# A change to a kernel

A Trainium2 kernel in Tile. Each change is traced through the code before it is run; then its result is given, and at the end why.

## The inputs

From the reference program:

~~~python
D_MODEL = 1024
BATCH = 1
SEQ = 1024
DEPTH = 1
MIX_WIDTH = D_MODEL
POOL_WIDTH = MIX_WIDTH // 2
POOL_WINDOWS = (2, 4, 8, 16)
N_POOL_GROUPS = len(POOL_WINDOWS)
POOL_GROUP_WIDTH = POOL_WIDTH // N_POOL_GROUPS
ATTN_WIDTH = MIX_WIDTH - POOL_WIDTH
HEAD_DIM = 64
N_HEADS = ATTN_WIDTH // HEAD_DIM
IN_WIDTH = POOL_WIDTH + 3 * ATTN_WIDTH + N_HEADS
D_FF = 4 * D_MODEL
BLOCK_Q = 128
LN_EPS = 1e-5
NEG_INF = -1e30
ALPHA = float((2.0 * DEPTH) ** 0.25)
BETA = float((8.0 * DEPTH) ** -0.25)
kernel_name = "hybrid_pool_fox_postnorm_trunk"
_drawn_inputs = setup_inputs
def setup_inputs(seed: int = 0) -> dict:
    key = jax.random.key(seed)
    ks = jax.random.split(key, 12)
    f32 = jnp.float32
    x = jax.random.normal(ks[0], (BATCH, SEQ, D_MODEL), f32)
    w_in = jax.random.normal(ks[1], (DEPTH, D_MODEL, IN_WIDTH), f32) * D_MODEL ** -0.5
    col_scale = np.ones((IN_WIDTH,), np.float32)
    col_scale[:POOL_WIDTH] = BETA
    col_scale[POOL_WIDTH + 2 * ATTN_WIDTH:POOL_WIDTH + 3 * ATTN_WIDTH] = BETA
    w_in = w_in * jnp.asarray(col_scale)
    b_f = 3.0 + 0.5 * jax.random.normal(ks[2], (DEPTH, N_HEADS), f32)
    pool_w = jax.random.normal(ks[3], (DEPTH, N_POOL_GROUPS, POOL_GROUP_WIDTH, POOL_GROUP_WIDTH), f32) * POOL_GROUP_WIDTH ** -0.5
    pool_scale = 1.0 + 0.1 * jax.random.normal(ks[4], (DEPTH, POOL_WIDTH), f32)
    w_out = jax.random.normal(ks[5], (DEPTH, MIX_WIDTH, D_MODEL), f32) * (MIX_WIDTH ** -0.5 * BETA)
    ln1_g = 1.0 + 0.05 * jax.random.normal(ks[6], (DEPTH, D_MODEL), f32)
    ln1_b = 0.02 * jax.random.normal(ks[7], (DEPTH, D_MODEL), f32)
    w_mlp1 = jax.random.normal(ks[8], (DEPTH, D_MODEL, D_FF), f32) * D_MODEL ** -0.5
    w_mlp2 = jax.random.normal(ks[9], (DEPTH, D_FF, D_MODEL), f32) * (D_FF ** -0.5 * BETA)
    ln2_g = 1.0 + 0.05 * jax.random.normal(ks[10], (DEPTH, D_MODEL), f32)
    ln2_b = 0.02 * jax.random.normal(ks[11], (DEPTH, D_MODEL), f32)
    return {"x": x, "w_in": w_in, "b_f": b_f, "pool_w": pool_w, "pool_scale": pool_scale,
            "w_out": w_out, "ln1_g": ln1_g, "ln1_b": ln1_b, "w_mlp1": w_mlp1,
            "w_mlp2": w_mlp2, "ln2_g": ln2_g, "ln2_b": ln2_b}
def setup_inputs(seed=0):
    import zlib
    import numpy as np
    out = dict(_drawn_inputs(seed))
    spreads = {}
    factors = {'b_f': 32.216, 'pool_scale': 3.062, 'ln1_b': 2.752, 'ln2_b': 2.835}
    for name, (base, spread) in spreads.items():
        noise = np.random.default_rng([zlib.crc32(name.encode()), seed]).standard_normal(out[name].shape)
        drawn = base * np.exp(spread * noise) if base else spread * noise
        out[name] = __import__('jax').numpy.asarray(drawn.astype(out[name].dtype))
    for name, factor in factors.items():
        out[name] = (out[name] * factor).astype(out[name].dtype)
    return out
~~~

## The kernel

This version passes the check below. Lines that stand in the diff are not repeated here, as marked.

~~~python
# ... lines 1 to 4 stand in the diff
from concourse import mybir
from concourse.masks import make_identity
from concourse._compat import with_exitstack
F32 = mybir.dt.float32
F32R = mybir.dt.float32r
BF16 = mybir.dt.bfloat16
AF = mybir.ActivationFunctionType
ALU = mybir.AluOpType
P = 128
S = 1024
D = 1024
NT = S // P
KT = D // P
NH = 8
HD = 64
NPAIR = NH // 2
NG = 4
FF = 4096
NF = FF // P
CH = 512
NCH = S // CH
VW = 260
ALPHA = float(2.0 ** 0.25)
# ... lines 28 to 34 stand in the diff
    nc = tc.nc
# ... lines 36 to 42 stand in the diff
        return sb.tile([P] + list(shape), dt, tag=tag, bufs=NBUF[tag], name=f"{tag}{uid[0]}")
    def small(shape, tag, dt=F32, bufs=1, pool=None):
        uid[0] += 1
        return (pool or sb).tile(list(shape), dt, tag=tag, bufs=bufs, name=f"{tag}_{uid[0]}")
    PBUF = {"s": 3, "pt": 2, "pv": 1, "mm": 2}
    CYCLE = ("s", "pt", "s", "mm", "s", "pt", "pv", "mm")
    rr = [0]
    def bank(tag=None):
        uid[0] += 1
        if tag is None:
            tag = CYCLE[rr[0] % 8]
            rr[0] += 1
        return ps.tile([P, CH], F32, tag=tag, bufs=PBUF[tag], name=f"{tag}{uid[0]}")
# ... lines 56 to 68 stand in the diff
        nc.tensor.matmul(dst, a[1], b[0], start=False, stop=last)
    ident = small([P, P], "ident")
    make_identity(nc, ident)
    identb = small([P, P], "identb", BF16)
    nc.vector.tensor_copy(identb, ident)
    maskb = small([P, P], "maskb", BF16)
    nc.gpsimd.memset(maskb, 0.0)
    nc.gpsimd.affine_select(
        out=maskb, in_=maskb, pattern=[[-1, P]], compare_op=ALU.is_ge,
        fill=MASK, base=0, channel_multiplier=1,
    )
    bf_sb = small([P, NH], "bf")
    ps_sb = small([P, NG], "psc")
    eps_sb = small([P, 1], "eps")
    nc.gpsimd.memset(eps_sb, EPS / 4)
    icnt = small([P, 16], "icnt")
    for i in range(15):
        nc.gpsimd.memset(icnt[:, i : i + 1], 1.0 / (i + 1))
# ... lines 87 to 94 stand in the diff
        for k in range(2):
            if c == 0 and kp == 0:
# ... lines 97 to 103 stand in the diff
    def load_wvf(kp):
        st = slot("S", [2, 2 * VW], F32)
        hi, lo = slot("A", [2, 2 * VW]), slot("A", [2, 2 * VW])
        wv.append((hi, lo))
        if kp:
            nc.sync.dma_start(st, wvf[kp])
        for k in range(2):
            pieces = [slice(0, VW), slice(VW, 2 * VW)] if kp == 0 and k == 0 else [slice(0, 2 * VW)]
            for c in pieces:
                if kp == 0:
                    nc.sync.dma_start(st[:, k, c], wvf[kp, :, k, c])
                split(hi[:, k, c], lo[:, k, c], st[:, k, c])
                yield
    V = [None] * NT
    z = small([P, NT, NH], "z")
    def vf_mm(t, half, dst, k):
        x = xs[t // 4, k]
        tok = slice((t % 4) * P, (t % 4 + 1) * P)
        cols = slice(half * VW, (half + 1) * VW)
        w = wv[k // 2]
# ... lines 124 to 130 stand in the diff
        nc.vector.tensor_tensor(vv[:, :, 1, :], sv, vv[:, :, 0, :].bitcast(F32), ALU.subtract)
        hs = slice(4 * half, 4 * half + 4)
        nc.vector.tensor_tensor(z[:, t, hs], src[:, 4 * HD : VW], bf_sb[:, hs], ALU.add)
    for kp in range(4):
        g = load_wvf(kp)
        if kp == 0:
            next(g)
        load_x(0, kp)
        for _ in g:
            pass
    nc.sync.dma_start(bf_sb, bf)
    nc.sync.dma_start(ps_sb, pscale)
    acc0 = []
    for t in range(4):
        acc0.append(tuple(bank()[:, 0:VW] for _ in range(2)))
    for k in range(KT):
        for t in range(4):
            for half in range(2):
                vf_mm(t, half, acc0[t][half], k)
    for t in range(4):
        for half in range(2):
            vf_out(t, half, acc0[t][half])
    for kp in range(4):
        load_x(1, kp)
    for t in range(4, NT):
        for half in range(2):
            b = bank()[:, 0:VW]
            for k in range(KT):
                vf_mm(t, half, b, k)
            vf_out(t, half, b)
    zf = z.rearrange("p t h -> p (t h)")
    NZ = NT * NH
    def gate():
        gt = slot("Q", [5, NZ], F32)
        az, e, r, q, a = (gt[:, i] for i in range(5))
        nc.vector.tensor_scalar(az, zf, -1.0, None, ALU.mult)
        nc.vector.tensor_tensor(az, az, zf, ALU.max)
        nc.scalar.activation(e, az, AF.Exp, scale=-1.0)
        nc.vector.tensor_scalar(r, e, 2.0, None, ALU.add)
        nc.vector.reciprocal(r, r)
        nc.vector.tensor_tensor(e, e, r, ALU.mult)
        nc.vector.tensor_tensor(q, e, e, ALU.mult)
        n = 10
        nc.vector.tensor_scalar(a, q, 1.0 / (2 * n + 1), 1.0 / (2 * n - 1), ALU.mult, ALU.add)
        for i in range(n - 2, -1, -1):
            nc.vector.tensor_tensor(a, a, q, ALU.mult)
            nc.vector.tensor_scalar(a, a, 1.0 / (2 * i + 1), None, ALU.add)
        nc.vector.tensor_tensor(a, a, e, ALU.mult)
        nc.vector.tensor_scalar(r, zf, 0.0, None, ALU.min)
        nc.vector.scalar_tensor_tensor(a, a, 2.0, r, ALU.mult, ALU.subtract)
        return a
    def gate_sum(a):
        ls = slot("Q", [S], F32)
        for c in range(NCH):
            lt = bank()
            for i in range(4):
                t = 4 * c + i
                nc.tensor.transpose(lt[0:NH, i * P : (i + 1) * P], a[:, t * NH : (t + 1) * NH], ident)
            nc.scalar.copy(ls[0:NH, c * CH : (c + 1) * CH], lt[0:NH])
        cs = slot("Q", [S], F32)
        nc.vector.tensor_tensor_scan(cs[0:NH], ls[0:NH], ls[0:NH], 0.0, ALU.add, ALU.bypass)
        nc.sync.dma_start(ncf_dram, cs[0:NH])
    neglog = gate()
    def proj(dst, c, w):
        for k in range(KT):
            x = xs[c, k]
            three(dst, (w[0][:, k], w[1][:, k]), (x[:, 0], x[:, 1]), k == 0, k == KT - 1)
            yield
    def run(gen):
        for _ in gen:
# ... lines 201 to 207 stand in the diff
            for _ in proj(dst, c, w):
                yield
            nc.scalar.copy(u[:, c * CH : (c + 1) * CH], dst)
        win = 2 << g
        cur = u
        sh = 1
        while sh < win:
            nxt = slot("Q", [S], F32)
            nc.vector.tensor_tensor(nxt[:, sh:], cur[:, sh:], cur[:, : S - sh], ALU.add)
            nc.vector.tensor_copy(nxt[:, :sh], cur[:, :sh])
            cur = nxt
            sh *= 2
        d = slot("Q", [S], F32)
        nc.vector.scalar_tensor_tensor(d[:, win - 1 :], cur[:, win - 1 :], 1.0 / win, u[:, win - 1 :], ALU.mult, ALU.subtract)
        nc.vector.tensor_tensor(d[:, : win - 1], cur[:, : win - 1], icnt[:, : win - 1], ALU.mult)
        nc.vector.tensor_tensor(d[:, : win - 1], d[:, : win - 1], u[:, : win - 1], ALU.subtract)
        dh, dl = slot(slots, [S]), slot(slots, [S])
        split(dh, dl, d)
        pooled[g] = (dh, dl)
        yield
# ... lines 228 to 234 stand in the diff
        for c in range(NCH):
            cs = slice(c * CH, (c + 1) * CH)
            dst = bank("mm" if g in LATE else None)
            three(dst, (pw[:, 0], pw[:, 1]), (dh[:, cs], dl[:, cs]), True, True)
            nc.scalar.activation(mx[:, cs], dst, AF.Copy, scale=ps_sb[:, g : g + 1])
        nc.sync.dma_start(mix_dram[:, :, g, :].rearrange("m p t -> p m t"), mx.rearrange("p (m t) -> p m t", m=4))
    for g in EARLY:
        run(pool_group(g, None, "A"))
        if g == EARLY[0]:
            gate_sum(neglog)
    QK = {}
    def qk_proj(p, tag=None):
# ... lines 247 to 253 stand in the diff
            for _ in proj(kp, c, w):
                yield
            nc.scalar.copy(KS[0][lo_, cs], kp[lo_])
# ... lines 257 to 263 stand in the diff
            qp = bank(tag)
            for _ in proj(qp, c, w):
                yield
            for e, r in ((0, lo_), (1, hi_)):
                nc.scalar.mul(Q1[e][r, cs], qp[r], sc)
                nc.vector.scalar_tensor_tensor(Q2[e][r, cs], qp[r], sc, Q1[e][r, cs].bitcast(F32), ALU.mult, ALU.subtract)
            for e, r, o in ((0, lo_, hi_), (1, hi_, lo_)):
                nc.vector.tensor_copy(Q1[e][o, cs], Q1[e][r, cs].bitcast(F32))
                nc.vector.tensor_copy(Q2[e][o, cs], Q2[e][r, cs].bitcast(F32))
    gate_rows, rsum = {}, {}
    def att_probs(p, e, m):
        KS, Q1, Q2 = (part[e] for part in QK[p])
        h = 2 * p + e
        if h not in gate_rows:
            gate_rows[h] = slot("A", [S], F32)
            rsum[h] = small([P, NT], "rsum", bufs=3)
            nc.sync.dma_start(gate_rows[h], ncf_dram[h : h + 1, :].to_broadcast([P, S]))
        nb = gate_rows[h]
        prob = []
        for i in (2 * m, 2 * m + 1):
            nk = (i + 1) * P
            n2 = nk if m % 2 else 256 * (m + 1)
            qs = slice(i * P, (i + 1) * P)
            pt = slot("A", [S], F32)
            top = BIG
            for a in range(0, nk, CH):
                b = min(n2, a + CH)
                diag = a <= i * P < b
                sp = bank("s")[:, : b - a]
                nc.tensor.matmul(sp, Q1[:, qs], KS[:, a:b], start=True, stop=False)
                nc.tensor.matmul(sp, Q2[:, qs], KS[:, a:b], start=False, stop=not diag)
                if diag:
                    nc.tensor.matmul(sp[:, i * P - a : (i + 1) * P - a], identb, maskb, start=False, stop=True)
                b = min(nk, b)
                nm = small([P, 1], "nm", bufs=8)
                nc.vector.tensor_tensor_reduce(pt[:, a:b], sp[:, : b - a], nb[:, a:b], -1.0, top, ALU.add, ALU.min, nm)
                top = nm
            nc.scalar.activation(pt[:, :nk], pt[:, :nk], AF.Exp, bias=nm, scale=-1.0, accum_out=rsum[h][:, i : i + 1])
            prob.append(pt)
        return prob
    def att_values(p, e, m, prob):
        h = 2 * p + e
        rows = slice(e * HD, (e + 1) * HD)
        orow = slice((1 - e) * HD, (2 - e) * HD)
        ov = bank("pv")[:, 0:256]
        def turned(jp):
            tp = bank("pt")
            tt = slot("A", [2, CH])
            if jp < m:
                blocks = [(jj * 256 + ii * P, 2 * jp + jj, ii) for jj in range(2) for ii in range(2)]
                ev = slice(0, CH)
            else:
                blocks = [(P, 2 * jp + 1, 1), (2 * P, 2 * jp, 0), (3 * P, 2 * jp, 1)]
                ev = slice(P, CH)
                nc.gpsimd.memset(tt[:, :, 0:P].bitcast(F32), 0.0)
            for col, j, ii in blocks:
                nc.tensor.transpose(tp[:, col : col + P], prob[ii][:, j * P : (j + 1) * P], ident)
            nc.scalar.copy(tt[:, 0, ev], tp[:, ev])
            nc.vector.tensor_tensor(tt[:, 1, ev], tp[:, ev], tt[:, 0, ev].bitcast(F32), ALU.subtract)
            return tt
        nxt = turned(0)
        for jp in range(m + 1):
            tt = nxt
            if jp < m:
                nxt = turned(jp + 1)
            fillstep()
            mov = ((0, 256), (256, CH)) if jp < m else ((256, CH), (0, 256))
            for s in range(2):
                for jj in range(2):
                    j = 2 * jp + jj
                    a, b = mov[jj]
                    nc.tensor.matmul(
# ... lines 336 to 342 stand in the diff
        if p == NPAIR - 1:
            row_scales(h, 2 * m, 2)
        elif m == 3:
            row_scales(h, 0, NT)
    def row_scales(h, i, n):
        ri = small([P, NT], "ri", bufs=2)
# ... lines 349 to 355 stand in the diff
    for _ in range(2 * KT):
        next(g0)
    pool_linear(EARLY[0], "A")
    run(g0)
    def last_fill():
        for g in LATE:
            yield from pool_group(g, "mm")
            pool_linear(g, "Q")
    fill = {"gen": iter(()), "credit": 0.0, "rate": 0.0}
    def fillstep():
        fill["credit"] += fill["rate"]
        while fill["credit"] >= 1.0:
            fill["credit"] -= 1.0
            next(fill["gen"], None)
    pend = None
    for p in range(NPAIR):
        if p + 1 < NPAIR:
            order = [(p, e, m) for e in range(2) for m in range(4)]
            gen, pieces, over = qk_proj(p + 1, "mm"), 4 * KT + 1, 28
        else:
            order = [(p, e, m) for m in range(4) for e in range(2)]
            gen, pieces, over = last_fill(), (2 * KT + 2) * len(LATE), 14
        fill.update(gen=gen, credit=0.0, rate=pieces / over)
        for unit in order:
            prob = att_probs(*unit)
            if pend is None:
                for g in EARLY[1:]:
                    pool_linear(g, "A")
            fillstep()
            if pend is not None:
                att_values(*pend)
# ... lines 387 to 409 stand in the diff
        def scaled(c):
            nc.vector.scalar_tensor_tensor(y[:, c], y[:, c], mv[:, 0:1], gam[:, c], ALU.subtract, ALU.mult)
        if by != "pool":
            scaled(cols[0])
        nc.vector.reciprocal(q, s)
        nc.vector.scalar_tensor_tensor(q, q, v, s, ALU.mult, ALU.add)
        nc.vector.reciprocal(r, q)
        if by != "pool":
            scaled(cols[1])
# ... lines 419 to 426 stand in the diff
            nc.scalar.activation(y, y, AF.Identity, scale=r, bias=n)
            nc.gpsimd.tensor_tensor(y, y, gam, ALU.mult)
        else:
            nc.scalar.mul(y, y, r)
# ... lines 431 to 453 stand in the diff
            mf = slot("S", [4, 256], F32)
            nc.sync.dma_start(mf, mix_dram[m, :, 4 * half : 4 * half + 4, :])
            if half:
                rb = slot("S", [NPAIR, 256], F32)
                for e in range(2):
                    rows = rin_dram[e::2, m * 256 : (m + 1) * 256].rearrange("(o p) t -> o p t", o=1)
                    nc.sync.dma_start(rb[e * HD : (e + 1) * HD], rows.to_broadcast([HD, NPAIR, 256]))
                nc.vector.tensor_tensor(mf, mf, rb, ALU.mult)
            hi, lo = slot("Q", [4, 256]), slot("Q", [4, 256])
            split(hi, lo, mf)
            mh.append((hi, lo))
        for t in (2 * m, 2 * m + 1):
# ... lines 466 to 530 stand in the diff
    import concourse.tile as _tile
    from concourse import mybir as _mybir
    from concourse.bass_utils import run_bass_kernel_spmd as _run
    a = {k: _np.asarray(v) for k, v in inputs.items()}
    x = a["x"].reshape(S, D)
    w_in = a["w_in"].reshape(D, 4 * CH + NH)
    wv = w_in[:, 3 * CH : 4 * CH]
    wf = w_in[:, 4 * CH :]
    vf = _np.concatenate([wv[:, :256], wf[:, :4], wv[:, 256:], wf[:, 4:]], axis=1)
    ops = [
        ("xT", x.T.reshape(4, 2, P, NCH, CH).transpose(3, 0, 2, 1, 4)),
        ("xn", x.reshape(NT, P, D)),
        ("wuqk", w_in[:, : 3 * CH].reshape(KT, P, 12, P).transpose(2, 1, 0, 3)),
        ("wvf", vf.reshape(4, 2, P, 2 * VW).transpose(0, 2, 1, 3)),
        ("bf", _np.broadcast_to(a["b_f"].reshape(1, NH), (P, NH))),
        ("poolw", a["pool_w"].reshape(NG, P, P).transpose(1, 0, 2)),
        ("pscale", a["pool_scale"].reshape(NG, P).T),
        ("wout", a["w_out"].reshape(KT, P, D)),
        ("g1", a["ln1_g"].reshape(1, D)),
        ("b1", a["ln1_b"].reshape(1, D)),
        ("w1", a["w_mlp1"].reshape(KT, P, NF, P).transpose(2, 1, 0, 3)),
        ("w2", a["w_mlp2"].reshape(NF, P, D)),
        ("g2", a["ln2_g"].reshape(1, D)),
        ("b2", a["ln2_b"].reshape(1, D)),
    ]
    nc = _bacc.Bacc("TRN2", target_bir_lowering=False, num_devices=1)
    arrays, args = {}, []
    for name, v in ops:
        v = _np.ascontiguousarray(v)
        arrays[f"in_{name}_dram"] = v
        args.append(nc.dram_tensor(f"in_{name}_dram", v.shape, _mybir.dt.from_np(v.dtype), kind="ExternalInput").ap())
    out = nc.dram_tensor("out_0_dram", (NT, P, D), F32, kind="ExternalOutput").ap()
    with _tile.TileContext(nc) as tc:
        trunk(tc, *args, out)
    r = _run(nc, [arrays], core_ids=[0])
    return r.results[0]["out_0_dram"].reshape(inputs["x"].shape)
~~~

## The check

Each version is built for the chip and then run in the instruction-level simulator with its race detector on. The run must end, and the outputs must be finite and agree with the reference within bounds. A version can fail by a data race, a semaphore race, a deadlock, NaN or inf, wrong values, a read of memory that it has not written, or a refusal by the build. The simulator fills memory that was never written with NaN and refuses most reads of bytes that still belong to an earlier tile. Tile gives a tile its slot at its first write; tiles of one tag take their slots in the order in which the code first writes them, while other ready work may be reordered; a deadlock over slots is found when the kernel is built.

## Change 1, to the kernel above

~~~diff
--- before.py
+++ after.py
@@ -1,4 +1,3 @@
-import math
 from contextlib import ExitStack
 import concourse.bass as bass
 import concourse.tile as tile
@@ -28,7 +27,6 @@
 EPS = 1e-5
 MASK = -1e30
 BIG = 3e38
-GF = 4
 EARLY, LATE = (3, 2, 1), (0,)
 @with_exitstack
 def trunk(ctx, tc, xT, xn, wuqk, wvf, bf, poolw, pscale, wout, g1, b1, w1, w2, g2, b2, out):
@@ -36,7 +34,7 @@
     sb = ctx.enter_context(tc.tile_pool(name="sb", bufs=1, reuse_waits="tile"))
     ps = ctx.enter_context(tc.tile_pool(name="ps", bufs=1, space=bass.MemoryType.PSUM))
     dr = ctx.enter_context(tc.tile_pool(name="dr", bufs=1, space=bass.MemoryType.DRAM))
-    NBUF = {"X": 16, "V": 8, "Q": 10, "A": 9, "W": 4, "S": 3}
+    NBUF = {"S": 3, "U": 2, "B": 14, "Q": 10, "A": 9}
     uid = [0]
     def slot(tag, shape, dt=F32R):
         uid[0] += 1
@@ -56,13 +54,12 @@
     def split(hi, lo, src):
         nc.scalar.copy(hi, src)
         nc.vector.tensor_tensor(lo, src, hi.bitcast(F32), ALU.subtract)
-    def load_split(tag, src, shape):
-        n = int(math.prod(shape))
-        st = slot("S", shape, F32)
+    def load_w(src):
+        st = slot("S", [KT, P], F32)
         nc.sync.dma_start(st, src)
-        hi, lo = slot(tag, shape), slot(tag, shape)
-        split(hi, lo, st)
-        return hi, lo
+        w = slot("B", [2, KT, P])
+        split(w[:, 0], w[:, 1], st)
+        return w[:, 0], w[:, 1]
     def three(dst, a, b, first, last):
         nc.tensor.matmul(dst, a[0], b[0], start=first, stop=False)
         nc.tensor.matmul(dst, a[0], b[1], start=False, stop=False)
@@ -87,8 +84,6 @@
     ncf_dram = dr.tile([NH, S], F32, name="ncf_dram")
     rin_dram = dr.tile([NH, S], F32, name="rin_dram")
     mix_dram = dr.tile([4, P, 8, 256], F32, name="mix_dram")
-    sm = tc.tile_pool(name="sm", bufs=1, side="right", reuse_waits="tile")
-    smp = sm.__enter__()
     xs = {}
     def load_x(c, kp):
         st = slot("Q" if c == 0 else "S", [2, CH], F32)
@@ -97,7 +92,9 @@
                 nc.sync.dma_start(st[:, k], xT[c, kp, :, k])
             elif k == 0:
                 nc.sync.dma_start(st, xT[c, kp])
-            t = slot("X", [2, CH])
+            if k == 0:
+                x = slot("B", [2, 2, CH])
+            t = x[:, k]
             split(t[:, 0], t[:, 1], st[:, k])
             xs[c, 2 * kp + k] = t
     wv = []
@@ -124,7 +121,8 @@
         three(dst, (x[:, 0, tok], x[:, 1, tok]), (w[0][:, k % 2, cols], w[1][:, k % 2, cols]), k == 0, k == KT - 1)
     def vf_out(t, half, src):
         if V[t] is None:
-            V[t] = slot("V", [NH, 2, HD])
+            v2 = slot("B", [2, NH, 2, HD])
+            V[t - t % 2], V[t - t % 2 + 1] = v2[:, 0], v2[:, 1]
         vv = V[t][:, 4 * half : 4 * half + 4]
         sv = src[:, 0 : 4 * HD].rearrange("p (h d) -> p h d", h=4)
         nc.scalar.copy(vv[:, :, 0, :], sv)
@@ -201,7 +199,7 @@
             pass
     pooled = {}
     def pool_group(g, tag=None, slots="Q"):
-        w = load_split("W", wuqk[g], [KT, P])
+        w = load_w(wuqk[g])
         u = slot(slots, [S], F32)
         for c in range(NCH):
             dst = bank(tag)
@@ -228,7 +226,7 @@
     def pool_linear(g, slots):
         st = slot("S", [P], F32)
         nc.sync.dma_start(st, poolw[:, g])
-        pw = small([P, 2, P], "pw", F32R, pool=smp)
+        pw = slot("U", [2, P])
         split(pw[:, 0], pw[:, 1], st)
         dh, dl = pooled[g]
         mx = slot(slots, [S], F32)
@@ -247,7 +245,7 @@
         KS, Q1, Q2 = zip(*([slot("Q", [S]) for _ in range(3)] for _ in range(2)))
         QK[p] = (KS, Q1, Q2)
         lo_, hi_ = slice(0, HD), slice(HD, P)
-        w = load_split("W", wuqk[2 * NPAIR + p], [KT, P])
+        w = load_w(wuqk[2 * NPAIR + p])
         for c in range(NCH):
             cs = slice(c * CH, (c + 1) * CH)
             kp = bank(tag)
@@ -257,7 +255,7 @@
             nc.scalar.copy(KS[1][hi_, cs], kp[hi_])
             nc.vector.tensor_tensor(KS[0][hi_, cs], kp[lo_], KS[0][lo_, cs].bitcast(F32), ALU.subtract)
             nc.vector.tensor_tensor(KS[1][lo_, cs], kp[hi_], KS[1][hi_, cs].bitcast(F32), ALU.subtract)
-        w = load_split("W", wuqk[NPAIR + p], [KT, P])
+        w = load_w(wuqk[NPAIR + p])
         sc = HD ** -0.5
         for c in range(NCH):
             cs = slice(c * CH, (c + 1) * CH)
@@ -336,7 +334,7 @@
                         ov, V[j][:, h].rearrange("p s d -> p (s d)"), tt[:, s, a:b],
                         start=(j == 0 and s == 0), stop=(j == 2 * m + 1 and s == 1),
                     )
-        mx = small([P, 256], "mx", bufs=2, pool=smp)
+        mx = slot("U", [256], F32)
         nc.scalar.copy(mx[rows], ov[orow])
         nc.vector.tensor_tensor(mx[rows], ov[rows], mx[rows], ALU.add)
         nc.sync.dma_start(mix_dram[m, rows, NG + p, :], mx[rows])
@@ -349,7 +347,7 @@
         nc.vector.reciprocal(ri[:, :n], rsum[h][:, i : i + n])
         tp = bank("pt")
         nc.tensor.transpose(tp[0:n, 0:P], ri[:, :n], ident)
-        row = small([NT, P], "row", bufs=2, pool=smp)
+        row = small([NT, P], "row")
         nc.scalar.copy(row[0:n], tp[0:n, 0:P])
         nc.sync.dma_start(rin_dram[h, i * P : (i + n) * P].rearrange("(i q) -> i q", q=P), row[0:n])
     g0 = qk_proj(0)
@@ -387,23 +385,31 @@
             pend = (*unit, prob)
         run(gen)
     att_values(*pend)
-    sm.__exit__(None, None, None)
-    wo = [load_split("X", wout[k], [D]) for k in range(KT)]
+    x1_dram = dr.tile([NT, P, D], F32, name="x1_dram")
+    hid_dram = dr.tile([NF // 2, P, 2, 7, CH], F32, name="hid_dram")
+    H = KT // 2
+    VI = {b: i for i, b in enumerate(("A12", "A11", "S1", "S2", "S3", "S4", "A22"))}
+    wo = []
+    for kp in range(KT // 2):
+        hi, lo = slot("B", [2, D]), slot("B", [2, D])
+        for k in range(2):
+            st = slot("S", [D], F32)
+            nc.sync.dma_start(st, wout[2 * kp + k])
+            split(hi[:, k], lo[:, k], st)
+            wo.append((hi[:, k], lo[:, k]))
     def load_row(tag, src):
         t = slot(tag, [D], F32)
         nc.sync.dma_start(t, src.to_broadcast([P, D]))
         return t
-    def norm(y, parts, gam, bet, res=None, store=None, by="vector"):
+    def norm(y, gam, bet, store, parts=(), res=None, by="vector"):
         cols = [slice(0, CH), slice(CH, D)]
         st = small([P, 4, 6], "bns", bufs=2)
         mv, rt = small([P, 2], "mv", bufs=2), small([P, 5], "rt", bufs=2)
-        for i, (c, part) in enumerate(parts):
-            if res is None:
-                nc.vector.tensor_tensor(y[:, c], y[:, c], part, ALU.add)
-            else:
-                nc.vector.scalar_tensor_tensor(y[:, c], res[:, c], ALPHA, part, ALU.mult, ALU.add)
+        for i, c in enumerate(cols):
+            if parts:
+                nc.vector.scalar_tensor_tensor(y[:, c], res[:, c], ALPHA, parts[i], ALU.mult, ALU.add)
             nc.vector.bn_stats(st[:, i], y[:, c])
-        nc.vector.bn_aggr(mv, st[:, : len(parts)])
+        nc.vector.bn_aggr(mv, st[:, :2])
         v, s, q, r, n = (rt[:, i : i + 1] for i in range(5))
         nc.scalar.activation(s, mv[:, 1:2], AF.Sqrt, bias=eps_sb, scale=0.25)
         nc.vector.tensor_scalar(v, mv[:, 1:2], EPS, 0.25, ALU.add, ALU.mult)
@@ -419,8 +425,7 @@
         if by == "vector":
             for c in cols:
                 nc.vector.scalar_tensor_tensor(y[:, c], y[:, c], r, bet[:, c], ALU.mult, ALU.add)
-                if store is not None:
-                    nc.sync.dma_start(store[:, c], y[:, c])
+                nc.sync.dma_start(store[:, c], y[:, c])
             return
         if by == "pool":
             nc.vector.tensor_scalar(n, mv[:, 0:1], r, -1.0, ALU.mult, ALU.mult)
@@ -431,23 +436,133 @@
         nc.gpsimd.tensor_tensor(y, y, bet, ALU.add)
         nc.sync.dma_start(store, y)
     gam, bet = load_row("Q", g1), load_row("Q", b1)
-    acc = []
-    x1T = {}
-    def x1_transposed(t):
-        c = t // 4
-        ts_ = slice((t % 4) * P, (t % 4 + 1) * P)
-        for kq in range(KT // 4):
+    A = {b: (slot("B", [H, CH]), slot("B", [H, CH])) for b in ("A11", "A12")}
+    R0, R1, A22, raw22 = {}, {}, {}, {}
+    def split_to(blk, j, src):
+        js = slice(j * P, (j + 1) * P)
+        hi, lo = (a[:, :, js] for a in A[blk])
+        split(hi, lo, src)
+    def x1_transposed(t, y):
+        j = t % 4
+        tps = []
+        for half in range(2):
             tp = bank()
             for k in range(4):
-                nc.tensor.transpose(tp[:, k * P : (k + 1) * P], acc[t][:, (4 * kq + k) * P : (4 * kq + k + 1) * P], ident)
-            for k2 in range(2):
-                kp = 2 * kq + k2
-                if (c, kp) not in x1T:
-                    x1T[c, kp] = (slot("VX"[c], [2, CH]), slot("VX"[c], [2, CH]))
-                hi, lo = (a[:, :, ts_] for a in x1T[c, kp])
-                src = tp[:, k2 * 256 : (k2 + 1) * 256].rearrange("p (k t) -> p k t", k=2)
-                nc.scalar.copy(hi, src)
-                nc.vector.tensor_tensor(lo, src, hi.bitcast(F32), ALU.subtract)
+                nc.tensor.transpose(tp[:, k * P : (k + 1) * P], y[:, (4 * half + k) * P : (4 * half + k + 1) * P], ident)
+            tps.append(tp.rearrange("p (k t) -> p k t", k=4))
+        if t < 4:
+            R0[j] = slot("A", [2, H, P], F32)
+            for half in range(2):
+                split_to(("A11", "A12")[half], j, tps[half])
+                nc.scalar.copy(R0[j][:, half], tps[half])
+            return
+        tag = "A" if j < 2 else "Q"
+        R1[j] = r = slot(tag, [2, H, P], F32)
+        if j % 2 == 0:
+            raw22[j // 2] = slot(tag, [2, H, P], F32)
+        A22[j] = a22 = raw22[j // 2][:, j % 2]
+        nc.scalar.copy(a22, tps[1])
+        nc.vector.tensor_tensor(r[:, 0], R0[j][:, 0], tps[0], ALU.subtract)
+        nc.vector.tensor_tensor(r[:, 1], tps[0], a22, ALU.subtract)
+        nc.vector.tensor_tensor(R0[j][:, 0], r[:, 1], R0[j][:, 0], ALU.subtract)
+        nc.gpsimd.tensor_tensor(R0[j][:, 1], R0[j][:, 1], R0[j][:, 0], ALU.add)
+    def product(dst, b, a, first):
+        for k in range(H):
+            for i, (x, y) in enumerate(((0, 0), (0, 1), (1, 0))):
+                nc.tensor.matmul(
+                    dst, b[x][:, k], A[a][y][:, k], start=first and k == 0 and i == 0,
+                    stop=k == H - 1 and i == 2, skip_group_check=not first,
+                )
+    class Unit:
+        def __init__(self, u):
+            self.u, self.v = u, {}
+        def load_f(self):
+            self.f = slot("S", [2, H, P], F32)
+            nc.sync.dma_start(self.f.rearrange("p b k f -> p (b k) f"), w1[2 * self.u])
+        def load_g(self, tag="S"):
+            self.g = slot(tag, [2, H, P], F32)
+            nc.sync.dma_start(self.g.rearrange("p b k f -> p (b k) f"), w1[2 * self.u + 1])
+        def keep(self, names, hi, lo, raw):
+            split(hi, lo, raw)
+            for i, name in enumerate(names):
+                self.v[name] = (hi[:, i], lo[:, i])
+        def split_f(self, tag="Q"):
+            if tag == "B":
+                w = slot("B", [2, 2, H, P])
+                hi, lo = w[:, 0], w[:, 1]
+            else:
+                hi, lo = slot(tag, [2, H, P]), slot(tag, [2, H, P])
+            self.keep(("B11", "B21"), hi, lo, self.f)
+        def sums(self, eng=None):
+            eng = eng or nc.vector
+            f, g = self.f, self.g
+            self.t2 = slot("U", [H, P], F32)
+            eng.tensor_tensor(f[:, 0], f[:, 0], g[:, 0], ALU.add)
+            eng.tensor_tensor(self.t2, g[:, 1], f[:, 0], ALU.add)
+            eng.tensor_tensor(f[:, 1], self.t2, f[:, 1], ALU.add)
+            eng.tensor_tensor(g[:, 0], g[:, 1], g[:, 0], ALU.add)
+        def split_t2(self):
+            v = slot("Q", [2, 1, H, P])
+            self.keep(("T2",), v[:, 0], v[:, 1], self.t2.rearrange("p (o k) f -> p o k f", o=1))
+        def split_t14(self):
+            self.keep(("T1", "T4"), slot("Q", [2, H, P]), slot("Q", [2, H, P]), self.f)
+        def split_t3b(self):
+            self.keep(("T3", "B22"), slot("Q", [2, H, P]), slot("Q", [2, H, P]), self.g)
+        def p1(self):
+            self.b1 = bank()
+            product(self.b1, self.v["B11"], "A11", True)
+            self.u1 = slot("U", [CH], F32)
+            nc.scalar.copy(self.u1, self.b1)
+        def p2(self):
+            b3 = bank()
+            product(b3, self.v["B21"], "A12", True)
+            self.ra = slot("A", [2, CH], F32)
+            nc.vector.tensor_tensor(self.ra[:, 1], b3, self.u1, ALU.add)
+        def p6(self):
+            product(self.b1, self.v["T2"], "S2", False)
+            self.cc = slot("Q", [2, CH], F32)
+            nc.scalar.copy(self.cc[:, 0], self.b1)
+        def p5(self):
+            self.b2 = bank()
+            product(self.b2, self.v["T1"], "S1", True)
+            nc.scalar.copy(self.cc[:, 1], self.b2)
+        def p7(self):
+            product(self.b1, self.v["T3"], "S3", False)
+            self.rb = slot("A", [2, CH], F32)
+            nc.vector.tensor_tensor(self.rb[:, 1], self.cc[:, 1], self.b1, ALU.subtract)
+        def p3(self):
+            product(self.b2, self.v["B22"], "S4", False)
+            nc.vector.tensor_tensor(self.ra[:, 0], self.b2, self.cc[:, 0], ALU.subtract)
+            nc.scalar.activation(self.ra, self.ra, AF.Relu)
+            nc.scalar.activation(self.ra, self.ra, AF.Square)
+        def p4(self):
+            product(self.b1, self.v["T4"], "A22", False)
+            nc.scalar.activation(self.rb[:, 0], self.b1, AF.Relu)
+            nc.scalar.activation(self.rb[:, 1], self.rb[:, 1], AF.Relu)
+            nc.scalar.activation(self.rb, self.rb, AF.Square)
+            ra, rb = self.ra, self.rb
+            self.sa, self.sb = slot("A", [2, CH], F32), slot("A", [2, CH], F32)
+            nc.vector.tensor_tensor(self.sb[:, 0], ra[:, 1], rb[:, 0], ALU.subtract)
+            nc.vector.tensor_tensor(self.sa[:, 0], rb[:, 0], rb[:, 1], ALU.subtract)
+        def sums_s(self):
+            nc.vector.tensor_tensor(self.sa[:, 1], self.sa[:, 0], self.ra[:, 1], ALU.subtract)
+            nc.vector.tensor_tensor(self.sb[:, 1], self.ra[:, 0], self.sa[:, 1], ALU.add)
+        def out(self, name, x):
+            n, i = x.shape[1], VI[name]
+            hi = slot("A", [n, CH])
+            nc.scalar.copy(hi, x)
+            nc.vector.tensor_tensor(x, x, hi.bitcast(F32), ALU.subtract)
+            nc.sync.dma_start(hid_dram[self.u, :, 0, i : i + n], hi.bitcast(F32))
+            nc.sync.dma_start(hid_dram[self.u, :, 1, i : i + n], x)
+        def out_r(self):
+            self.out("A12", self.ra)
+            self.out("A22", self.rb[:, 1:2])
+        def out_s(self):
+            self.out("S1", self.sa)
+            self.out("S3", self.sb)
+    NU = NF // 2
+    units = [Unit(u) for u in range(NU)]
+    last = None
     for m in range(4):
         mh = []
         for half in range(2):
@@ -466,65 +581,235 @@
             ts_ = slice((t % 2) * P, (t % 2 + 1) * P)
             xt = slot("A", [D], F32)
             nc.sync.dma_start(xt, xn[t])
-            if t >= 2:
-                x1_transposed(t - 2)
-            yp = [(slice(n * CH, (n + 1) * CH), bank()) for n in range(2)]
-            for ns, part in yp:
+            if t == NT - 1:
+                for un in units[:2]:
+                    un.load_f()
+                    un.split_f("B")
+                    if un.u == 0:
+                        un.load_g()
+                        un.sums(nc.gpsimd)
+            yp = [bank() for n in range(2)]
+            for n, part in enumerate(yp):
+                ns = slice(n * CH, (n + 1) * CH)
                 for k in range(KT):
                     a = mh[k // 4]
                     three(part, (a[0][:, k % 4, ts_], a[1][:, k % 4, ts_]), (wo[k][0][:, ns], wo[k][1][:, ns]), k == 0, k == KT - 1)
-            y = slot("A", [D], F32)
-            norm(y, yp, gam, bet, res=xt)
-            acc.append(y)
-    sm2 = ctx.enter_context(tc.tile_pool(name="sm2", bufs=1, side="right", reuse_waits="tile"))
-    class Hidden:
-        def __init__(self, f):
-            self.w = load_split("W", w1[f], [KT, P])
-            self.out = (slot("Q", [S]), slot("Q", [S]))
-        def chunk(self, c):
-            cs = slice(c * CH, (c + 1) * CH)
-            dst = bank()
-            for k in range(KT):
-                x = x1T[c, k // 2]
-                three(dst, (self.w[0][:, k], self.w[1][:, k]), (x[0][:, k % 2], x[1][:, k % 2]), k == 0, k == KT - 1)
-            r = small([P, CH], "relu", bufs=2, pool=sm2)
-            nc.scalar.activation(r, dst, AF.Relu)
-            nc.vector.tensor_tensor(r, r, r, ALU.mult)
-            split(self.out[0][:, cs], self.out[1][:, cs], r)
-    head = [Hidden(f) for f in range(2)]
-    head[0].chunk(0)
-    x1_transposed(NT - 2)
-    head[1].chunk(0)
-    x1_transposed(NT - 1)
-    def mlp1(f):
-        h = head[f] if f < 2 else Hidden(f)
-        for c in range(f < 2, NCH):
-            h.chunk(c)
-        return h.out
-    ng = NF // GF
-    for g in range(ng):
-        fs = range(g * GF, (g + 1) * GF)
-        hid = [mlp1(f) for f in fs]
-        wt = [load_split("X", w2[f], [D]) for f in fs]
-        if g == ng - 1:
-            gam, bet = load_row("W", g2), load_row("W", b2)
-        for t in range(NT):
-            ts_ = slice(t * P, (t + 1) * P)
-            last = g == ng - 1
-            cuts = [0, CH, D]
-            if last and t == NT - 1:
-                cuts.insert(2, D - CH // 2)
-            parts = [(slice(a, b), bank()[:, : b - a]) for a, b in zip(cuts, cuts[1:])]
-            y = acc[t]
-            for ns, part in parts:
-                for i in range(GF):
-                    three(part, (hid[i][0][:, ts_], hid[i][1][:, ts_]), (wt[i][0][:, ns], wt[i][1][:, ns]), i == 0, i == GF - 1)
-                if g == 0:
-                    nc.vector.scalar_tensor_tensor(y[:, ns], y[:, ns], ALPHA, part, ALU.mult, ALU.add)
-                elif not last:
-                    nc.vector.tensor_tensor(y[:, ns], y[:, ns], part, ALU.add)
-            if last:
-                norm(y, parts, gam, bet, store=out[t], by="pool" if t < NT - 2 else "both" if t < NT - 1 else "vector")
+            if last is not None:
+                x1_transposed(*last)
+            norm(xt, gam, bet, x1_dram[t], yp, xt)
+            last = (t, xt)
+    def block(name, src):
+        A[name] = (slot("B", [H, CH]), slot("B", [H, CH]))
+        for j in range(4):
+            split_to(name, j, src(j))
+    first, second, third = units[:3]
+    second.load_g("A")
+    for un in (first, second):
+        un.p1()
+        un.p2()
+    x1_transposed(*last)
+    block("S2", lambda j: R0[j][:, 0])
+    first.split_t2()
+    first.split_t14()
+    second.sums()
+    second.split_t2()
+    first.p6()
+    second.p6()
+    block("S1", lambda j: R1[j][:, 1])
+    block("S3", lambda j: R1[j][:, 0])
+    second.split_t14()
+    first.p5()
+    second.p5()
+    third.load_f()
+    block("S4", lambda j: R0[j][:, 1])
+    first.split_t3b()
+    block("A22", lambda j: A22[j])
+    second.split_t3b()
+    first.p7()
+    second.p7()
+    first.p3()
+    third.split_f()
+    third.load_g()
+    second.p3()
+    third.sums()
+    first.p4()
+    third.split_t2()
+    third.p1()
+    second.p4()
+    first.sums_s()
+    third.split_t14()
+    third.p2()
+    first.out_r()
+    units[3].load_f()
+    units[3].split_f()
+    third.p6()
+    first.out_s()
+    second.sums_s()
+    units[3].load_g()
+    third.split_t3b()
+    units[3].sums()
+    third.p5()
+    second.out_r()
+    units[3].split_t2()
+    VERSIONS = ("B11", "B21", "T2", "T1", "T3", "B22", "T4")
+    c0, c1 = slice(0, CH), slice(CH, D)
+    tt = nc.vector.tensor_tensor
+    y, k3s, t2b, rows = {}, {}, {}, {}
+    class Pair:
+        def __init__(self, u):
+            self.u, self.v = u, {}
+        def load_f(self):
+            self.f = slot("S", [2, CH], F32)
+            nc.sync.dma_start(self.f.rearrange("p b n -> p (b n)"), w2[2 * self.u])
+        def load_g(self):
+            self.g = slot("S", [2, CH], F32)
+            nc.sync.dma_start(self.g.rearrange("p b n -> p (b n)"), w2[2 * self.u + 1])
+        def put(self, name, hi, lo, raw):
+            self.v[name] = (hi, lo)
+            split(hi, lo, raw)
+        def split_b(self):
+            w = slot("B", [2, 2, CH])
+            self.put("B11", w[:, 0, 0], w[:, 0, 1], self.f[:, 0])
+            self.put("B21", w[:, 1, 0], w[:, 1, 1], self.g[:, 0])
+        def sums(self):
+            f, g = self.f, self.g
+            self.t2 = slot("U", [CH], F32)
+            tt(f[:, 0], f[:, 0], f[:, 1], ALU.add)
+            tt(self.t2, g[:, 1], f[:, 0], ALU.add)
+            tt(g[:, 0], self.t2, g[:, 0], ALU.add)
+            tt(f[:, 1], g[:, 1], f[:, 1], ALU.add)
+        def split_t2(self):
+            i = self.u % 4
+            if self.u in (0, 2):
+                t2b[i // 2] = slot("B", [2, 2, CH])
+            w = t2b[i // 2][:, i % 2]
+            self.put("T2", w[:, 0], w[:, 1], self.t2)
+        def both(self, names, raw):
+            w = slot("B", [2, 2, CH])
+            split(w[:, 0], w[:, 1], raw)
+            for i, name in enumerate(names):
+                self.v[name] = (w[:, 0, i], w[:, 1, i])
+        def split_t13(self):
+            self.both(("T1", "T3"), self.f)
+        def split_t4b(self):
+            self.both(("T4", "B22"), self.g)
+    pairs = [Pair(u) for u in range(NU)]
+    nh = [0]
+    NS = NU + 3
+    class Step:
+        def __init__(self, s):
+            self.s, self.q = s, s % 4
+            self.us = [u for u in range(s - 3, s + 1) if 0 <= u < NU]
+            self.first, self.final = s < 4, s >= NS - 4
+            self.h = {}
+        def load(self, names):
+            n, i = len(names), VI[names[0]]
+            per = 2 // n * 2 if n == 1 else 2
+            qs = slice(self.q * P, (self.q + 1) * P)
+            for a in range(0, len(self.us), per):
+                h = slot("Q" if nh[0] % 11 < 8 else "A", [per, 2, n, P])
+                nh[0] += 1
+                for e, u in enumerate(self.us[a : a + per]):
+                    nc.sync.dma_start(h[:, e].bitcast(F32), hid_dram[u, :, :, i : i + n, qs])
+                    for k, name in enumerate(names):
+                        self.h[u, name] = h[:, e, :, k]
+        def load_y(self):
+            for t in (self.q, self.q + 4):
+                y[t] = slot("Q" if self.q == 0 else "A", [D], F32)
+                nc.sync.dma_start(y[t], x1_dram[t])
+        def prod(self, dst, a, b, first, last=True):
+            for u in self.us:
+                h, w = self.h[u, a], pairs[u].v[b]
+                for j, (p_, q_) in enumerate(((0, 0), (0, 1), (1, 0))):
+                    nc.tensor.matmul(
+                        dst, h[:, p_], w[q_], start=first and u == self.us[0] and j == 0,
+                        stop=last and u == self.us[-1] and j == 2, skip_group_check=not first,
+                    )
+        def into(self, second, c, src, fresh, op=ALU.add):
+            dst = y[self.q + 4 * second][:, c]
+            if fresh and self.first:
+                nc.vector.scalar_tensor_tensor(dst, dst, ALPHA, src, ALU.mult, op)
+            else:
+                tt(dst, dst, src, op)
+        def p1(self):
+            self.k1 = bank("s")
+            self.prod(self.k1, "A11", "B11", True)
+            self.into(0, c0, self.k1, True)
+        def p2(self):
+            if self.first:
+                k3s[self.q] = bank("pt" if self.q < 2 else "mm")
+            self.prod(k3s[self.q], "A12", "B21", self.first, self.final)
+            if self.final:
+                self.into(0, c0, k3s[self.q], False)
+        def p6(self):
+            self.prod(self.k1, "S2", "T2", False)
+            self.into(0, c1, self.k1, True, ALU.subtract)
+        def p5(self):
+            self.k2 = bank("pv")
+            self.prod(self.k2, "S1", "T1", True)
+            self.into(1, c1, self.k2, True)
+        def p7(self):
+            self.prod(self.k1, "S3", "T3", False)
+            self.into(1, c1, self.k1, False, ALU.subtract)
+        def p3(self):
+            self.prod(self.k2, "S4", "B22", False)
+            self.into(0, c1, self.k2, False)
+            if self.final:
+                norm(y[self.q], *rows["gb"], out[self.q], by="both" if self.s == NS - 1 else "pool")
+        def p4(self):
+            self.prod(self.k1, "A22", "T4", False)
+            self.into(1, c0, self.k1, True)
+            if self.final:
+                norm(y[self.q + 4], *rows["gb"], out[self.q + 4], by="vector" if self.s == NS - 1 else "pool")
+    steps = [Step(s) for s in range(NS)]
+    chain = units[2:] + steps
+    after = {}
+    def at(i, place, *fns):
+        after.setdefault((i, place), []).extend(fns)
+    for i, x in enumerate(chain):
+        if isinstance(x, Unit):
+            if x.u >= 4:
+                at(i - 1, 0, x.load_f)
+                at(i - 1, 2, x.load_g)
+                at(i - 1, 3, x.split_f)
+                at(i - 1, 4, x.sums)
+                at(i - 1, 6, x.split_t2)
+            if x.u >= 3:
+                at(i, 1, x.split_t14)
+                at(i, 4, x.split_t3b)
+            at(i + 1, 7, x.sums_s)
+            at(i + 2, 1, x.out_r)
+            at(i + 2, 2, x.out_s)
+        else:
+            if x.s < NU:
+                p = pairs[x.s]
+                at(i - 1, 0, p.load_f)
+                at(i - 1, 2, p.load_g)
+                at(i - 1, 3, p.split_b)
+                at(i - 1, 4, p.sums)
+                at(i - 1, 5, p.split_t2)
+                at(i, 2, p.split_t13)
+                at(i, 6, p.split_t4b)
+            if x.first:
+                at(i - 1, 4, x.load_y)
+            at(i - 1, 5, lambda x=x: x.load(("A12", "A11")))
+            at(i, 0, lambda x=x: x.load(("S1", "S2")))
+            at(i, 2, lambda x=x: x.load(("S3", "S4")))
+            at(i, 4, lambda x=x: x.load(("A22",)))
+            if x.s == NS - 4:
+                at(i - 1, 6, lambda: rows.update(gb=(load_row("S", g2), load_row("S", b2))))
+    at(1, 1, second.out_s)
+    def places(i, n):
+        for f in after.pop((i, n), ()):
+            f()
+    for i in range(1, len(chain) + 1):
+        cur, prev = chain[i] if i < len(chain) else None, chain[i - 1]
+        places(i, 0)
+        for n, (x, f) in enumerate(((cur, "p1"), (prev, "p7"), (cur, "p2"), (prev, "p3"), (cur, "p6"), (prev, "p4"), (cur, "p5"))):
+            if x:
+                getattr(x, f)()
+            places(i, n + 1)
+    assert not after, after.keys()
 def kernel(**inputs):
     import numpy as _np
     import concourse.bacc as _bacc
~~~

### Trace

1. Hunks in order.
- `math` and `GF` go.
- `NBUF`: X, V and W merge into B (14 slots), U (2 slots) is new.
- `load_w`: one B tile `[2, KT, P]`.
- Pool `sm` goes; `pw` and `mx` move to U; `row` drops to one buffer.
- `load_x`: one B tile per `kp`. `vf_out`: one B tile per two `t`.
- `wo`: two B tiles per `kp`. New `x1_dram` and `hid_dram`.
- `norm` is reworked and always stores.
- `x1_transposed`, `product`, `Unit`: seven-product MLP1 using B, Q, A, S, U and cycled banks.
- `Pair`, `Step`, `chain`: seven-product MLP2 with fixed banks.

2. SBUF per partition. B 14×8 = 112 KiB, Q 40, A 9×4160 B = 37440 B, S 3×4160 B = 12480 B, U 2×2 KiB: 209664 B. Smalls: ident 512, identb and maskb 512, z 256, row 512, and about 1000 B of padded scalars: about 212400 B. The Trainium skill (SBUF — State Buffer) gives about 208 KiB usable, 212992 B. The old total was X 64 + V 32 + W 16 = 112 KiB, plus `smp` (1024 + 2048 + 1024 = 4096 B, equal to U). New growth is `row`, 512 B. The margin is a few hundred bytes; it fits narrowly.

3. Attention phase. B holds x 8, V 4, weights 2: 14. `vf_out` t=0 sets V[0] and V[1]; t=1 finds `V[1]` set. `wo` first writes come after x and V have been read, so they only wait. U: `pw` and `mx` are short-lived, and their readers need no further U slot.

4. Algebra of MLP1. R0 = (A11, A12); r0 = A11−A21 = S3; r1 = A21−A22 = S1; R0[0] = S1−A11 = S2; R0[1] = A12+S2 = S4.
With f0 = B11, f1 = B21, g0 = B12, g1 = B22: T1 = B11+B12, T2 = B22+T1, T4 = T2+B21, T3 = B22+B12.
- `ra[1]` = A12B21 + A11B11 = C11.
- cc0 = A11B11 + S2T2, b2 = S1T1 + S4B22, `ra[0]` = b2 − cc0. The A21 terms are T1−T2+B22 = 0. The A22 terms are −T1−B22+T2 = 0. The A11 terms are −B22−B11+T2 = B12. The A12 term is B22. This is C12.
- After p7, b1 has A11(B11−T2+T3) = 0, A21(T2−T3) = A21B11, and −A22T2. `rb[1]` = cc1 − b1 = A21B12 + A22B22 = C22.
- After p4, b1 = A21B11 + A22B21 = C21.
The names match `VI`: `ra` = (A12, A11), `sa` = (S1, S2), `sb` = (S3, S4). `split_f` copies `f` before `sums` overwrites it.

5. Algebra of MLP2. `p1` adds only k1 = A11B11 and `p2` adds k3 to the top-left block. `p6` computes `ALPHA*y − k1`, and `p3` adds k2: C12. `p5` adds k2 and `p7` subtracts k1: C22. `p4` adds k1: C21. Each of the four blocks has one `fresh` call. Quarter q=0 runs steps 0, 4, 8, 12, 16, covering units 0, 1–4, 5–8, 9–12, 13–15: all 16. Step 18 covers unit 15 only. `t2b[i//2]` is rewritten by `pairs[4]` after step 3's p6, the last reader of pair 0's T2; Tile orders that write.

6. Does accumulation survive the reads in between? `b1` is read, then extended with `start=False`. The Trainium skill (PSUM — Partial Sum Buffer) states that the written-bits stay set until the next `first_mm` on that bank and that a synchronised read within a group is allowed. Each tile owns its bank, so the additions land. The refusal risk lies in `skip_group_check`, passed on every continuation.

7. PSUM slots in the unit phase. Calls to `bank()` before it: 8+8 in V, 2+2+2+2 for pools and `gate_sum`, 4 in `qk_proj(0)`, 6 in `pool_linear`: 34. The m loop adds 16+14: 64, index 0.
Unit 0: b1 s, b3 pt. Unit 1: b1 s, b3 mm. Transposes of t=7: s, pt. b2 of unit 0: pv. b2 of unit 1: mm (index 7). Unit 2: b1 s, b3 pt, b2 s (index 10). Live in s at that point: both earlier b1 tiles ended at p4, so there is room.
Unit 3: b1 mm, b3 s, b2 pt. Unit 4: b1 pv, b3 mm, b2 s. Unit 5: pt, s, mm. Unit 6: s, pt, pv. Unit 7: mm, s, pt. Unit 8: s, mm, s. The period is 8 units.
Each pv holder ends before the next request (unit 4's p4 runs in unit 5's trip; unit 6's p5 comes later). At most three banks are live. Unit 15 repeats unit 7: b1 mm, b2 pt. `k3s[0]` takes the other pt slot. `k3s[1]` comes after unit 15's p3. In the steps, k3s fills pt and mm, k1 uses two of three s slots, and k2 is freed at p3 before the next p5. No cycle.

8. B slots. During t=7: wo 8, A11/A12 4, two unit weights 2: 14. After wo: A11/A12 4 + five blocks 10 = 14, but unit weights end at p2 before `block("A22")`. In the transition, `pairs[0].split_b` follows unit 15's p2, so A11/A12 are free; split_b, t2b, split_t13 take three of four slots. `split_t4b` follows unit 15's p4, when all are free. Steady state: t2b 2, split_b 4 (the new one follows `cur` p2, which ended pair s−3), t13 4, t4b 4 (after prev p4): 14. `split_t13` follows prev p7. It closes exactly.

9. A slots in the m loop. At t=7: R0 4, R1[0..1] 2, raw22[0] 1, xt6 and xt7: 9. xt6 is freed by its transposes; `load_g("A")` takes that slot. `first.p2` then needs `ra` in A. Live: R0 4, R1 2, raw22, xt7, `second.g`: 9. `ra` waits until xt7 is transposed. Those transposes need s and pt banks: b3 of unit 0 holds one pt slot, the other pt slot is free, and s has a third slot. They take a new slot in Q (j=3), not in A. Tile may reorder ready work across tags, but tags order first writes: pt order is b3, then the transpose, and both get slots. xt7 frees; `first.ra` proceeds. `second.ra` needs another slot. R0 is last read in `block("S4")`, R1 in S1/S3, which need only B and no later A write. `second.u1` waits on U behind `first.t2`, which `split_t2` frees via Q. R1[0] frees after S1 and S3, whose B slots exist once wo is released. The chain resolves through reordering.

10. U and Q. U order: t2(0), u1(0), u1(1), t2(1). Each release depends on work with free slots, as step 9 shows. In the steps, Q holds y 2 + h, A holds y 6 + h; live h stays near 2+2+2+1 plus the next loads, against 8+3. Rows in S: 2 from step 14's trip, beside `pairs[15]` f and g; `load_row` follows at place 6 and its second tile waits until `split_t13` in step 15, while p3 needs gam later. No cycle.

11. DRAM order. `hid_dram` for unit u is written at trip i+2; step 0 reads only unit 0. Step 15 reads unit 15, written at step 1. `h[:, e].bitcast(F32)` avoids a casting DMA on sync. For n=1, `per` = 4, shape 4 KiB; unwritten entries are never read. Whether a float32r operand written by DMA is accepted, the Trainium skill does not say. GpSimd touches SBUF only.

12. Weighing. No certain fault appears. The riskiest points are the A-slot squeeze in step 9, closed by `x1_transposed(*last)` writing to Q for j≥2, the narrow SBUF margin, and the DMA-written float32r tiles. The hi/lo splits keep the error small. The forecast is a pass, with deadlock the next most likely.

Verdict before the run: it passes the check (chance of passing: 66 in 100).

### Result

The version deadlocked.

~~~text
DeadlockException: Deadlock detected!
Tile A900_4704 (needed by I-4705, InstTensorCopy from kernel.py::553) is waiting for a slot of tag 'A' of pool 'sb' (bufs=9); all of that tag's slots are held by A849_4375, A853_4405, A883_4570, A884_4584, A889_4642, A890_4643, A894_4679, A895_4680, A899_4702.
Tile S960_5078 (needed by I-5079, InstDMACopy from kernel.py::481) is waiting for a slot of tag 'S' of pool 'sb' (bufs=3); all of that tag's slots are held by S924_4829, S937_4926, S947_4981.
Tile Q952_5017 (needed by I-5019, InstTensorCopy from kernel.py::55) is waiting for a slot of tag 'Q' of pool 'sb' (bufs=10); all of that tag's slots are held by Q896_4685, Q897_4686, Q905_4732, Q919_4801, Q920_4802, Q932_4886, Q942_4953, Q943_4954, Q950_4998, Q951_4999.
Tile U954_5021 (needed by I-5023, InstTensorTensor from kernel.py::501) is waiting for a slot of tag 'U' of pool 'sb' (bufs=2); all of that tag's slots are held by U918_4799, U939_4941.
Tile s971_5135 (needed by I-5136, InstMatmult from kernel.py::472) is waiting for a slot of tag 's' of pool 'ps' (bufs=3); all of that tag's slots are held by s892_4649, s925_4831, s959_5062.
If the tiles on a line above must be live at the same time, raise bufs= for their tag or give some of them another tag.
  line 848, in kernel: with _tile.TileContext(nc) as tc:
~~~

## Trying a fix

The first line of the message is the root. `A900_4704` is the first `hi` of `first.out_r()`. Counting names from `A849`, `first.ra`, the nine holders are: `A849` and `A853`, both `ra`; `A883` and `A884`, both `rb`; `A889`, `A890`, `A894` and `A895`, the `sa` and `sb` of both units; and `A899`, `third.ra`. The change calls `second.p4()` and `third.p2()` before `first.out_r()`, so eight tiles plus one fill A, while none of the first two units' results can leave without a tenth tile. The S, Q, U and s waits stand behind this. A repair must let one unit drain before the other takes `sa` and `sb`. More buffers would not fit the narrow SBUF margin; in the chain each unit already drains before the next `p4`, so only this start needs mending.

~~~diff
--- before.py
+++ after.py
@@ -636,9 +636,9 @@
     third.split_t2()
     third.p1()
+    first.sums_s()
+    first.out_r()
     second.p4()
-    first.sums_s()
     third.split_t14()
     third.p2()
-    first.out_r()
     units[3].load_f()
     units[3].split_f()
~~~

Six A tiles are live after `first.p4()`. The two `hi` tiles make eight, and their stores free four. Then `second.p4()` gives six, `third.ra` seven, and `first.out_s()` nine. `first.sums_s()` still reads `ra` before `out_r` overwrites it. In the later chain A stays within nine slots, and the loads of MLP2 span at most ten of their eleven slots. What remains is a fault in values, races or float32r handling that the build never reached. A pass is likelier. Chance of passing: 80 in 100.

The patched version stopped with an error in the simulator.

~~~text
RuntimeError: Attempt to read from psum tensor mm1284_7135 but that data is in the middle of an accumulation group. 
~~~

### A second try, on top of the first

The slot deadlock is gone and a fault that it hid shows. Counting names on from `U918`, `mm1284_7135` is `k3s[3]`, taken in step 3 and first read in step 15 by `self.into(0, c0, k3s[self.q], False)`. The change's `p2` calls `prod` with `self.first, self.final`. In step 3 `start` opens the group but `last` is false, so no matmul stops it. Steps 7, 11 and 15 pass `skip_group_check=not first`, true; the stop of step 15 therefore likely does not close the checked group, and the read is refused. Tiles `k1`, `k2` and `b1` stop in their checked product, continue unchecked and are read before this point without refusal. The repair stops the checked product of `k3s` likewise; all four tiles share the call. The Trainium skill (PSUM — Partial Sum Buffer) says that the stop flag leaves the written-bits, so sums continue.

~~~diff
--- before.py
+++ after.py
@@ -739,5 +739,5 @@
             if self.first:
                 k3s[self.q] = bank("pt" if self.q < 2 else "mm")
-            self.prod(k3s[self.q], "A12", "B21", self.first, self.final)
+            self.prod(k3s[self.q], "A12", "B21", self.first)
             if self.final:
                 self.into(0, c0, k3s[self.q], False)
~~~

Steps 0 to 3 now close the four groups in their checked products, and later steps add with `start=False`, as `k1` and `k2` do. Each `k3s` tile keeps its bank until its final read, so nothing clears its bits in between. No slot is added. The simulator had already reached step 15, which leaves the last four steps, the final norm and the comparison of values. Wrong values are the main risk left, and a pass is likely. Chance of passing: 88 in 100.

The patched version passed the check.

The run confirms both edits together: the build orders the instructions and the values agree. It was not run on a chip. The reorder cures the deadlock and gives up nothing of the change. The second edit alters only a `stop` flag: the sums are the same, and it quiets the check. The first try's "A repair must let one unit drain" is false: `first.out_r()` between `second.p4()` and `third.p2()` would meet eight holders and find the ninth slot free.

## Why change 1 failed

Tile decides the deadlock: tiles of one tag are first written in code order, and a slot returns only after its tile's last reader. Before the change the MLP kept `y` in A and its hidden tiles in Q, with no routine that needed an A tile to release others. The simulator's rule decides the second: a PSUM group that a matmul under the group check opens must be closed by a matmul under that check before it is read. Before, each group of the MLP ended in a `three` with `last` true before its read.

On a chip. The build stops while the instructions are being ordered, so no program exists and nothing reaches a chip.

The trace in hindsight. Step 9 counted tag A only as far as `second.ra` and closed with "The chain resolves through reordering." That holds for the squeeze it examined. No step continued the A count through the prologue from `first.p7()` to `first.out_r()`, although every `slot("A", ...)` call of `p7`, `p4` and `out` is printed.

Step 6 rightly found that the sums survive, and placed the refusal risk in `skip_group_check`. It did not ask whether each group is stopped by a checked matmul. The call with `self.first, self.final` in `p2` shows that `k3s` is the exception.

Step 12's "No certain fault appears" is therefore false, and it ranked the wrong A access as riskiest. Step 7's "At most three banks are live" is false: after `second.p5()` in the prologue, `b1` and `b2` of both units make four. The loop over `chain` also holds four at each unit's `p2`: `b1` and `b2` of `prev`, `b1` and `b3` of `cur`. That count is not a fault here, and the patched version keeps it.

To carry over. Where a hand-ordered sequence keeps several units in flight on one pool tag, count that tag's live tiles at every `slot` call to the end of the sequence. Check in particular any routine that must take a tile of the tag before it can release others of the same tag. For each PSUM tile that is summed over several calls, also check that matmuls under the group check start and stop its group before the first read.
